# A change to a kernel

A Trainium2 kernel in raw Bass. Each change is traced through the code before it is run; then its result is given, and at the end why.

## The inputs

From the reference program:

~~~python
D_MODEL = 1024
BATCH = 1
SEQ = 512
DEPTH = 2
EPS = 1e-6
A_WIDTH = 256
A_GROUPS = 4
A_GROUP_DIM = A_WIDTH // A_GROUPS
A_CHUNK = 128
MLA_HEADS = 8
Q_LORA = 384
KV_LORA = 256
QK_NOPE = 64
QK_ROPE = 32
V_DIM = 64
QK_DIM = QK_NOPE + QK_ROPE
ROPE_THETA = 10000.0
Q_BLOCK = 128
POOL_WINDOWS = (2, 4, 8, 16)
C_WIDTH = 256
C_GROUP = C_WIDTH // len(POOL_WINDOWS)
N_BRANCH = 3
SPLITS = (A_WIDTH, 2 * A_WIDTH, 2 * A_WIDTH + Q_LORA, 2 * A_WIDTH + Q_LORA + KV_LORA,
          2 * A_WIDTH + Q_LORA + KV_LORA + QK_ROPE,
          2 * A_WIDTH + Q_LORA + KV_LORA + QK_ROPE + C_WIDTH)
IN_COLS = SPLITS[-1] + N_BRANCH * D_MODEL
PEER_HEADS = 8
N_KEYS = 128
N_EXPERTS = N_KEYS * N_KEYS
PEER_DKEY = 256
PEER_HALF = PEER_DKEY // 2
PEER_TOPK = 16
PEER_BLOCK = 128
kernel_name = "hybrid_gated_mixers_peer_trunk"
_drawn_inputs = setup_inputs
def setup_inputs(seed: int = 0) -> dict:
    key = jax.random.key(seed)
    ks = jax.random.split(key, 24)
    f32 = jnp.float32
    nrm = lambda k, shape, s: jax.random.normal(k, shape, f32) * s
    L, D = DEPTH, D_MODEL
    x = nrm(ks[0], (BATCH, SEQ, D), 1.0)
    c = nrm(ks[1], (BATCH, D), 1.0)
    offs = jax.random.randint(ks[2], (BATCH, 1), 0, 4096, dtype=jnp.int32)
    positions = (offs + jnp.arange(SEQ, dtype=jnp.int32)[None, :]).astype(jnp.int32)
    return {
        "x": x,
        "c": c,
        "positions": positions,
        "w_mod": nrm(ks[3], (L, D, 6 * D), 0.5 * D ** -0.5),
        "b_mod": nrm(ks[4], (L, 6 * D), 0.02),
        "w_in": nrm(ks[5], (L, D, IN_COLS), D ** -0.5),
        "w_s": nrm(ks[6], (L, A_GROUPS, A_CHUNK, A_CHUNK), A_CHUNK ** -0.5),
        "b_s": 1.0 + nrm(ks[7], (L, A_GROUPS, A_CHUNK), 0.02),
        "q_norm": 1.0 + nrm(ks[8], (L, Q_LORA), 0.02),
        "w_uq": nrm(ks[9], (L, Q_LORA, MLA_HEADS * QK_DIM), Q_LORA ** -0.5),
        "kv_norm": 1.0 + nrm(ks[10], (L, KV_LORA), 0.02),
        "w_ukv": nrm(ks[11], (L, KV_LORA, MLA_HEADS * (QK_NOPE + V_DIM)), KV_LORA ** -0.5),
        "w_pool": nrm(ks[12], (L, len(POOL_WINDOWS), C_GROUP, C_GROUP), C_GROUP ** -0.5),
        "pool_scale": 1.0 + nrm(ks[13], (L, C_WIDTH), 0.02),
        "w_a": nrm(ks[14], (L, A_WIDTH, D), A_WIDTH ** -0.5),
        "w_b": nrm(ks[15], (L, MLA_HEADS * V_DIM, D), (MLA_HEADS * V_DIM) ** -0.5),
        "w_c": nrm(ks[16], (L, C_WIDTH, D), C_WIDTH ** -0.5),
        "w_o": nrm(ks[17], (L, D, D), D ** -0.5),
        "w_pq": nrm(ks[18], (L, D, PEER_HEADS * PEER_DKEY), D ** -0.5),
        "sub_keys": nrm(ks[19], (L, PEER_HEADS, 2, N_KEYS, PEER_HALF), PEER_HALF ** -0.5),
        "u_tab": nrm(ks[20], (L, N_EXPERTS, D), D ** -0.5),
        "v_tab": nrm(ks[21], (L, N_EXPERTS, D), 0.5),
        "final_norm": 1.0 + nrm(ks[22], (D,), 0.02),
    }
def setup_inputs(seed=0):
    import zlib
    import numpy as np
    out = dict(_drawn_inputs(seed))
    spreads = {}
    factors = {'b_s': 7.287, 'q_norm': 8.0, 'kv_norm': 8.0, 'pool_scale': 6.129, 'final_norm': 2.831}
    for name, (base, spread) in spreads.items():
        noise = np.random.default_rng([zlib.crc32(name.encode()), seed]).standard_normal(out[name].shape)
        drawn = base * np.exp(spread * noise) if base else spread * noise
        out[name] = __import__('jax').numpy.asarray(drawn.astype(out[name].dtype))
    for name, factor in factors.items():
        out[name] = (out[name] * factor).astype(out[name].dtype)
    return out
~~~

## The kernel

This version passes the check below. Parts that the changes do not touch are left out, as marked.

~~~python
from concourse import bass, mybir
from concourse.alu_op_type import AluOpType as ALU
import numpy as np
ACT = mybir.ActivationFunctionType
AX = mybir.AxisListType.X
F32 = mybir.dt.float32
F32R = mybir.dt.float32r
I32 = mybir.dt.int32
U32 = mybir.dt.uint32
BF16 = mybir.dt.bfloat16
ds = bass.ds
P = 128
DEPTH = 2
D = 1024
KC = D // P
S = 512
TT = S // P
EPS = 1e-6
HEADS, NOPE, ROPE, VD = 8, 64, 32, 64
QK = NOPE + ROPE
HALF = ROPE // 2
Q_LORA, KV_LORA = 384, 256
# ... lines 23 to 28 stand in the diff
SD = DB * P
# ... lines 30 to 36 stand in the diff
QT = 4
QUADS = P // QT
N_MOD = 6 * KC
MOD_FIRST = 2 * KC
N_MODX = N_MOD - MOD_FIRST
N_IN = 36
# ... lines 43 to 63 stand in the diff
def order_of_panels():
    order = []
# ... lines 66 to 77 left out
def mixer_steps():
# ... lines 79 to 101 left out
    for two in ((("ya", 0), ("ya", 1)), (("ya", 2), ("ya", 3)), (("win", 0), ("win", 1)),
                (("pool", 0), ("pool", 1)), (("win", 2), ("win", 3)), (("pool", 2), ("pool", 3))):
# ... lines 104 to 121 left out
                steps.append(("y", rounded))
                rounded += 1
# ... lines 124 to 136 stand in the diff
assert QUADS_AT + PER_QUAD * QUADS == P
MADE_AT = {}
# ... lines 139 to 141 left out
MOD_AT = {30 + 6 * i: i for i in range(MOD_FIRST)}
Y_ORDER = (0, 1, 6, 7, 2, 3, 4, 5)
# ... lines 144 to 171 stand in the diff
    top_of = [nc.sbuf_base + -nc.sbuf_base % 32]
    def sb(name, shape, dt=F32, at=None):
        size = (2 if dt == BF16 else 4) * int(np.prod(shape[1:]))
        size += -size % 32
        off = top_of[0] if at is None else at
        if at is None:
            top_of[0] += size
        return nc.alloc_sbuf_tensor_at(name, shape, dt, offset=off)
    x_sb = sb("x_sb", [P, KC, S])
    mov_at = top_of[0]
    mov = sb("mov", [P, 2, KC, S], F32R)
# ... lines 183 to 188 left out
    fin = sb("fin", [P, KC])
    ident = sb("ident", [P, P])
# ... lines 191 to 201 stand in the diff
    pscale = sb("pscale", [P, 2])
    bn6 = sb("bn6", [P, TT, 6])
# ... lines 204 to 243 left out
    assert top_of[0] <= nc.sbuf_usable_end, top_of[0]
    top_of[0] = free
    hst = sb("hst", [P, 2, SD])
    topv = sb("topv", [P, TT, PH, TOPK])
    sel1 = sb("sel1", [P, TT, PH, TOPK])
# ... lines 249 to 257 stand in the diff
    htok_at = top_of[0]
    htok = sb("htok", [P, D])
    urow = sb("urow", [P, UR, D])
    act_in = sb("act_in", [P, SLOTS])
    aw = sb("aw", [P, SLOTS])
# ... lines 263 to 274 left out
    topc = sb("topc", [P, TT, TOPK])
# ... lines 276 to 280 left out
    top_of[0] = pick_at
# ... lines 282 to 287 left out
    top_of[0] = pick_at
# ... lines 289 to 303 left out
    ps = nc.alloc_psum_tensor("ps", [P, 8, S], F32)
    sem = nc.alloc_semaphore
# ... lines 306 to 312 left out
    c_ready, identr_made = sem("c_ready"), sem("identr_made")
# ... lines 314 to 317 left out
    t_ready, t_hi, mov_ready = sem("t_ready"), sem("t_hi"), sem("mov_ready")
# ... lines 319 to 329 left out
    gate_in = [sem(f"gate_in{i}") for i in range(6)]
    merged, merged_hi, merged_lo = sem("merged"), sem("merged_hi"), sem("merged_lo")
# ... lines 332 to 337 stand in the diff
        sem("htok_turned"), sem("htok_ready"), sem("idu_ready"), sem("idv_ready"))
    u_in = [sem(f"u_in{i}") for i in range(UR)]
    v_in = [sem(f"v_in{i}") for i in range(VR)]
    dot_done, aw_gelu, aw_ready, aw_turned = sem("dot_done"), sem("aw_gelu"), sem("aw_ready"), sem("aw_turned")
# ... lines 342 to 346 left out
    stage_out = [sem("stage_out0"), sem("stage_out1")]
# ... lines 348 to 352 left out
    dve_step, setup_step = sem("dve_step"), sem("setup_step")
    def raw_n(m):
        return RAW_OF[("m", m)] if m < M_T else N_HEAD + m - M_T
    def wait_raw(eng, l, m, more=0):
        n = raw_n(m)
        eng.wait_ge(raw_in[n % RAW], l * (16 * RAW_USES) + more * (16 // RAW) + 16 * (n // RAW + 1))
# ... lines 359 to 368 left out
    def gemm(pe, l, m, src=mov, more=0, more_half=0, rows=None, chunks=range(KC), cols=S):
# ... lines 370 to 372 left out
        for k in chunks:
# ... lines 374 to 378 left out
            mm = nc.tensor.matmul(o, w[:, 1, k], src[:, 0, k, :cols], start=False, stop=(k == KC - 1))
# ... lines 380 to 388 left out
    def sum_squares(pe, l, q, bank, first, last):
        pe.wait_ge(sq_ready, l * SQ_ALL + q + 1)
        mm = nc.tensor.matmul(ps[:, bank], ones[:], sq[:, q % 2], start=first, stop=last)
# ... lines 392 to 405 left out
    def settle(eng):
        eng.nop(nofuse=True)
# ... lines 408 to 473 left out
    def _(pool):
        pool.dma_start(c_act[:], c.to_broadcast([P, D])).then_inc(c_in, 16)
        pool.dma_start(pos_i[:], pos).then_inc(start_in, 16)
        pool.dma_start(frq[:], freq).then_inc(start_in, 16)
        pool.dma_start(fin[:], fin_gain).then_inc(start_in, 16)
# ... lines 479 to 485 left out
        nc.gpsimd.affine_select(out=ident[:], in_=ident[:], compare_op=ALU.not_equal, fill=1.0, base=0,
                                pattern=[[1, P]], channel_multiplier=-1)
        nc.gpsimd.affine_select(out=causal[:], in_=causal[:], compare_op=ALU.is_ge, fill=-1.0e30, base=0,
                                pattern=[[-1, P]], channel_multiplier=1)
# ... lines 490 to 495 stand in the diff
            pool.wait_ge(rope_made, 1)
# ... lines 497 to 499 left out
            pool.dma_start(pscale[:], one(pool_scale)).then_inc(params_in, 16)
            pool.dma_start(wpl[:].rearrange("p a b -> p (a b)"), one(w_pool)).then_inc(params_in, 16)
            pool.wait_ge(mov_ready, l * (3 * KC) + 2)
# ... lines 503 to 508 stand in the diff
                    settle(pool)
                    pool.dma_start(wsT[:].rearrange("p a b -> p (a b)"), one(w_sT)).then_inc(mid_in, 16)
                    pool.dma_start(bsb[:].rearrange("p a b -> p (a b)"),
                                   b_s[ds(l, 1)].to_broadcast([P, 4 * P])).then_inc(mid_in, 16)
# ... lines 513 to 531 left out
            pool.dma_start(keys[:].rearrange("p a b -> p (a b)"), one(keysT)).then_inc(keys_in, 16)
            def load_g(n):
                settle(pool)
                pool.dma_start(gt[:, n % 2].rearrange("p b a t -> p (b a t)"),
                               g_d[n].rearrange("p b x -> p (b x)")).then_inc(gt_in[n % 2], 16)
# ... lines 537 to 543 left out
            def gather_u(k):
                pool.wait_ge(dot_done, l * SLOTS + k + 1)
                settle(pool)
                pool.indirect_dma_start(urow[:, k % UR], None, u_rows,
                                        bass.IndirectOffsetOnAxis(idu[:, k:k + 1], 0)).then_inc(u_in[k % UR], 16)
            def gather_v(q):
                pool.wait_ge(quad_done, l * QUADS + q + 1)
                for j in range(QT):
                    slot = q % 2 * QT + j
# ... lines 553 to 589 stand in the diff
                pool.wait_ge(w_made, l * P + j + 1)
                if j + 4 < P:
                    load_h(j + 4)
                if j % AG == AG - 1 and j // AG + 2 < P // AG:
                    load_g(j // AG + 2)
# ... lines 595 to 598 left out
                if j == DOTS_V:
                    gather_v(0)
                    gather_v(1)
                    pool.wait_ge(dot_done, UR + l * SLOTS + SLOTS)
# ... lines 603 to 610 left out
    def _(pe):
        pe.wait_ge(consts_made, 2)
        pe.wait_ge(identr_made, 1)
        with pe.Fori(0, DEPTH) as l:
# ... lines 615 to 619 left out
            for kind, i in STEPS:
# ... lines 621 to 626 left out
                elif kind == "flip":
                    pe.wait_ge(*banked(FLIPPED[i], l))
                    pe.wait_ge(flip_used, 1 + l * N_FLIP + i)
                    for t in range(TT):
                        mm = nc.tensor.transpose(ps[:, 7, t * P:(t + 1) * P],
# ... lines 632 to 637 left out
                elif kind == "proj":
# ... lines 639 to 645 left out
                    w, ks, first, width = (uq, 3, 0, HEADS * QK) if i < TT else (ukv, 2, 3, HEADS * (NOPE + VD))
                    for c0 in range(0, width, S):
                        c1 = min(c0 + S, width)
                        for k in range(ks):
                            mm = nc.tensor.matmul(flat[:, c0:c1], lat[:, first + k, t * P:(t + 1) * P],
# ... lines 651 to 675 left out
                elif kind == "win":
# ... lines 677 to 681 left out
                    for n in range(TT):
                        o = ps[r0:r0 + 64, 4 + i % 2, n * P:(n + 1) * P]
                        mm = nc.tensor.matmul(o, zp[:, n, i * 64:(i + 1) * 64], band[:, i if n else 8 + i],
                                              start=True, stop=(n == 0))
                        if n:
                            mm = nc.tensor.matmul(o, zp[:, n - 1, i * 64:(i + 1) * 64], band[:, 4 + i],
                                                  start=False, stop=True)
                    mm.then_inc(side_ready, 1)
                elif kind == "pool":
# ... lines 691 to 694 left out
                    mm = nc.tensor.matmul(ps[r0:r0 + 64, 4 + i % 2], wpl[r0:r0 + 64, i // 2],
# ... lines 696 to 708 left out
                elif kind == "pt":
# ... lines 710 to 713 left out
                    for j in range(t + 1):
                        mm = nc.tensor.transpose(ps[:, 4 + i % 2, j * P:(j + 1) * P],
                                                 pr[:, i % 2, j * P:(j + 1) * P], ident[:])
                    mm.then_inc(pt_ready, 1)
                elif kind == "pv":
                    two, t = divmod(i, TT)
# ... lines 720 to 722 left out
                    for j in range(t + 1):
                        for b in range(2):
                            h = 2 * two + b
                            mm = nc.tensor.matmul(ps[64 * b:64 * b + 64, 6 + two % 2, t * P:(t + 1) * P],
# ... lines 727 to 733 left out
            for i in range(KC):
# ... lines 735 to 738 left out
                for n, k in enumerate(Y_ORDER):
                    if i == 0:
                        pe.wait_ge(mov_ready, l * 3 * KC + KC + n + 1)
                    b = (0, 0, 1, 1, 1, 1, 2, 2)[k]
                    first, last = k in (0, 2, 6), k in (1, 5, 7)
# ... lines 744 to 746 left out
                    mm = nc.tensor.matmul(o, w[:, 1, k], mov[:, 0, k], start=False, stop=last)
                mm.then_inc(gemm_done, 1)
            for i in range(KC):
                gemm(pe, l, M_WO + i, src=mrg, rows=(merged_lo, l * KC) if i == 0 else None)
                if i == 1:
                    pe.wait_ge(merged, l * KC + KC)
# ... lines 753 to 765 stand in the diff
                            pe.wait_ge(keys_in, l * 16 + 16)
                        pe.wait_ge(*banked(m - 2, l, two * (2 + T_U)))
                        pe.wait_ge(score_used, 1 + l * 2 * PH + two * 4 + (2 * h + side))
                        for t in range(TT):
                            mm = nc.tensor.matmul(ps[:, 2 + side, t * P:(t + 1) * P],
                                                  qh[:, side, t * P:(t + 1) * P],
# ... lines 772 to 801 stand in the diff
                        gemm(pe, l, M_G + jj, more=b * (2 * BLK_U), more_half=b * BLK_U, cols=SD)
                        pe.wait_ge(hot2_ready, l * N_G + b * (2 * BLK_U) + jj + 1)
                        pe.wait_ge(hot_ready, l * N_G + b * (2 * BLK_U) + jj + 1)
                        pe.wait_ge(stage_ready, 2 + l * N_G + b * (2 * BLK_U) + jj - 1)
                        for t in range(GT):
                            mm = nc.tensor.matmul(ps[:, 4 + 2 * (jj % 2) + t // 4, t % 4 * P:(t % 4 + 1) * P],
                                                  hot2[:, jj % 2, t], hotg[:, jj % 2, t], start=True, stop=True)
                        mm.then_inc(gmm_done, 1)
            experts(M_R2, REST // 4)
            pe.wait_ge(sel_act, l + 1)
            pe.wait_ge(stage_ready, 2 + l * N_G + N_G)
            def weigh(at, j, first=False, last=False):
                pe.wait_ge(lo_done, 1 + l * M_ALL + at + (M_V + j + 1))
                pe.wait_ge(w_ready, l * P + at + (j + 1))
                w = whl[:, (M_V + j) % RING]
                for half in range(2):
                    hi, lo = (w[:, b, 4 * half:4 * half + 4].rearrange("p k c -> p (k c)") for b in range(2))
                    for t in (1, 2, 0):
# ... lines 820 to 825 left out
                        mm = nc.tensor.matmul(o, glo, hi, start=False, stop=last)
# ... lines 827 to 829 left out
            def quad(it, s, first=False, last=False):
# ... lines 831 to 833 left out
                for half in range(2):
                    for j in range(QT):
                        mm = nc.tensor.matmul(ps[32 * j:32 * j + 32, 6 + half], wzs[:, s % 2, j],
# ... lines 837 to 861 left out
            for c in range(KC):
# ... lines 863 to 866 left out
                for t in range(TT):
                    mm = nc.tensor.transpose(ps[:, bank, t * P:(t + 1) * P], otok[:, t, c * P:(c + 1) * P], ident[:])
# ... lines 869 to 873 left out
    def _(act):
# ... lines 875 to 899 left out
        for l in range(DEPTH):
            act.wait_ge(consts_made, 2)
            norm_h(l, 0)
            for kind, i in STEPS:
# ... lines 904 to 929 left out
                elif kind == "flip":
# ... lines 931 to 934 left out
                    else:
                        dst, j = ((vg, i - 1), (zp, i - 3))[i > 2]
                        ins = nc.scalar.copy(dst[:, :, j * P:(j + 1) * P], tiles)
# ... lines 938 to 985 left out
            for i in range(KC):
# ... lines 987 to 990 left out
                nc.scalar.copy(mrg[:, 0, i], ytmp[:, i % 2]).then_inc(merged_hi, 1)
# ... lines 992 to 997 left out
            def post_u(a, m):
# ... lines 999 to 1003 left out
                settle(act)
                act.dma_start(h_d[a], hst[:, a % 2]).then_inc(h_out[a % 2], 16)
            for h in range(PH):
# ... lines 1007 to 1022 stand in the diff
                    one = hotg[:, e % 2, t]
                    ins = nc.scalar.activation(one, one, ACT.Copy, scale=gT[:, e * GT + t:e * GT + t + 1])
                ins.then_inc(hot_ready, 1)
            for n in range(REST):
                split_hi(act, l, M_R1 + n + LEAD)
                if n == REST - 1:
                    act.wait_ge(sel_dve, l + 1)
                    scale_hot(0)
# ... lines 1031 to 1038 stand in the diff
                    scale_hot(e + 1)
                post_u(A_G + e, M_G + e)
# ... lines 1041 to 1047 stand in the diff
                               ).then_inc(stage_ready, 1)
            def weight_hi(j):
# ... lines 1050 to 1052 left out
                nc.scalar.copy(wgthl[:, j % 2, 0], wgt[:, j % 2]).then_inc(w_hi, 1)
# ... lines 1054 to 1058 left out
            for j in range(P):
# ... lines 1060 to 1063 left out
                if j == AW_AT:
                    act.wait_ge(dot_done, UR + l * SLOTS + SLOTS)
                    nc.scalar.activation(aw[:], act_in[:], ACT.Gelu_apprx_tanh).then_inc(aw_gelu, 1)
            for half in range(2):
                for t in (2, 0):
                    if (half, t) == (1, 0):
                        act.wait_ge(gemm_done, 1 + l * M_ALL + M_ALL)
                    else:
                        act.wait_ge(v_done, l * (2 * DB - 1) + half * DB + (3, None, 2)[t])
                    nc.scalar.copy(otok[:, t, half * S:(half + 1) * S], ps[:, 2 * t + half]).then_inc(otok_act, 1)
        for q in range(KC):
            act.wait_ge(x_added, DEPTH * KC + q + 1)
            square(act, DEPTH, q, x_sb[:, q])
# ... lines 1077 to 1083 stand in the diff
        def first_columns(start, stop):
            for i in range(start, stop):
# ... lines 1086 to 1092 stand in the diff
        setup.link(last)
        magic, tau = 12582912.0, 2 * np.pi
        parts = [6.28125, 0.0019340515136718750]
        parts.append(tau - sum(parts))
        setup.link(nc.vector.tensor_scalar(turns[:], ang[:], 1.0 / tau, magic, ALU.mult, ALU.add))
# ... lines 1098 to 1108 left out
        def norm_h(l, which):
# ... lines 1110 to 1112 left out
            for c in range(KC + 1):
                if c < KC:
                    if c >= 2:
                        dve.wait_ge(mov_ready, l * 3 * KC + (0, 2 * KC)[which] + c - 1)
                    nc.vector.scalar_tensor_tensor(ht[:, c % 2], x_sb[:, c], mod[:, sc + c:sc + c + 1], root[:],
                                                   ALU.mult, ALU.mult).then_inc(t_ready, 1)
                if c:
                    n = which * KC + c - 1
                    dve.wait_ge(t_hi, l * 2 * KC + n + 1)
                    nc.vector.scalar_tensor_tensor(mov[:, 1, c - 1], ht[:, (c - 1) % 2],
                                                   mod[:, sh + c - 1:sh + c], mov[:, 0, c - 1].bitcast(F32),
                                                   ALU.add, ALU.subtract).then_inc(mov_ready, 1)
# ... lines 1125 to 1131 stand in the diff
            norm_h(l, 0)
            for kind, i in STEPS:
# ... lines 1134 to 1264 left out
            for i in range(KC):
# ... lines 1266 to 1274 left out
                for b in range(3):
                    last = nc.vector.scalar_tensor_tensor(
# ... lines 1277 to 1337 left out
            def pairs2():
                settle(dve)
                for t in range(TT):
                    last = nc.vector.max(topc[:, t, 8:], cand2[:, t])
                chain.link(last)
                settle(dve)
                for t in range(TT):
# ... lines 1345 to 1351 stand in the diff
            def key_of(h, side):
                e3 = eq[:].rearrange("p t k r -> p (t k) r")
                chain.link(nc.vector.tensor_tensor(
                    e3, abf[:, side].rearrange("p t k -> p (t k)").unsqueeze(2).to_broadcast([P, TT * TOPK, TOPK]),
                    iota[:, :TOPK].unsqueeze(1).to_broadcast([P, TT * TOPK, TOPK]), ALU.is_equal))
# ... lines 1357 to 1367 stand in the diff
                    if j == 3:
                        best(h, 1)
# ... lines 1370 to 1374 left out
                        pairs_at()
                    if j == 7:
# ... lines 1377 to 1405 stand in the diff
                dve.wait_ge(gmm_done, 2 + l * N_G + e - 1)
                nc.vector.tensor_tensor(hotg[:, e % 2], eight(sel1T[:, e * GT:(e + 1) * GT]), io, ALU.is_equal
                                        ).then_inc(hot1_ready, 1)
                nc.vector.tensor_tensor(hot2[:, e % 2], eight(sel2T[:, e * GT:(e + 1) * GT]), io, ALU.is_equal
                                        ).then_inc(hot2_ready, 1)
            for n in range(REST):
                if n >= 2:
# ... lines 1413 to 1423 stand in the diff
                                            lbase[:], None, ALU.add).then_inc(idv_ready, 1)
                dots(n)
            for e in range(N_G):
                if e + 1 < N_G:
# ... lines 1428 to 1430 left out
            def weight(j):
# ... lines 1432 to 1436 left out
                nc.vector.tensor_tensor(wgt[:, j % 2].rearrange("p (b t) -> p b t", t=TB),
                                        hin[:, j % 4].rearrange("p (b t) -> p b t", t=TB),
                                        gt[:, j // 4 % 2, :, j % 4], ALU.mult).then_inc(w_made, 1)
# ... lines 1440 to 1477 left out
            for half in range(2):
                dve.wait_ge(v_done, l * (2 * DB - 1) + half * DB + 1)
                nc.vector.tensor_copy(otok[:, 1, half * S:(half + 1) * S], ps[:, 2 + half]).then_inc(otok_dve, 1)
                dve.wait_ge(quad_done, 2 + l * QUADS + QUADS)
                nc.vector.tensor_copy(otok[:, DB, half * S:(half + 1) * S], ps[:, 6 + half]).then_inc(otok_dve, 1)
            chain.link(nc.vector.tensor_scalar(lbase[:], lbase[:], float(N_EXP), None, ALU.add))
            for c in range(KC):
                dve.wait_ge(otok_turned, l * KC + c + 1)
# ... lines 1486 to 1495 stand in the diff
            nc.vector.scalar_tensor_tensor(x_sb[:, c], x_sb[:, c], fin[:, c:c + 1], root[:], ALU.mult, ALU.mult
                                           ).then_inc(out_ready, 1)
# ... lines 1498 to 1516 left out
def kernel(**inputs):
# ... lines 1518 to 1523 left out
    at = np.cumsum([0, 256, 256, Q_LORA, KV_LORA, ROPE, 256, 3 * D])
# ... lines 1525 to 1527 left out
    host = {
# ... lines 1529 to 1550 left out
        "v_tab": a["v_tab"].reshape(L * P, P, D),
        "fin_gain": _columns(a["final_norm"]),
    }
    nc = bacc.Bacc("TRN2", target_bir_lowering=False, num_devices=1)
# ... lines 1555 to 1561 stand in the diff
~~~

## The check

Each version is built for the chip and then run in the instruction-level simulator with its race detector on. The run must end, and the outputs must be finite and agree with the reference within bounds. A version can fail by a data race, a semaphore race, a deadlock, NaN or inf, wrong values, a read of memory that it has not written, or a refusal by the build. The simulator fills memory that was never written with NaN and refuses most reads of bytes that still belong to an earlier tile.

## Change 1, to the kernel above

~~~diff
--- before.py
+++ after.py
@@ -23,6 +23,7 @@
 WINDOWS = (2, 4, 8, 16)
 SCALE = 1.0 / float(np.sqrt(QK))
 NEG = -3.0e38
+MAGIC = 12582912.0
 PH, TOPK, NKEYS = 8, 16, 128
 TB = 32
 DB = 3
@@ -30,7 +31,7 @@
 NTB = SD // TB
 AG = 4
 GT = 8
-N_G = SD // GT
+N_G = (DB - 1) * P // GT
 SLOTS = PH * TOPK
 N_EXP = NKEYS * NKEYS
 UR, VR = 6, 8
@@ -43,21 +44,24 @@
 P_KR, P_ZV, P_ZU, P_ZP, P_GATE = 5, 6, 8, 10, 12
 FLIPPED = (P_KR, P_ZV, P_ZV + 1, P_ZP, P_ZP + 1)
 N_FLIP = len(FLIPPED)
-T_U = 8
+T_U = 10
 N_T = PH * (2 + T_U)
 REST = 8
 BLK_U = 4
+OH = SD - P
+TS = DB - 1
+N_OH = OH // TB
 M_ABC = N_IN
 M_WO = M_ABC + KC
 M_T = M_WO + KC
 M_R1 = M_T + N_T
 M_G = M_R1 + REST
-M_R2 = M_G + NTB * BLK_U
+M_R2 = M_G + N_G
 M_V = M_R2 + REST
 M_ALL = M_V + P
 A_R1 = PH * T_U
 A_G = A_R1 + REST
-A_R2 = A_G + NTB * BLK_U
+A_R2 = A_G + N_G
 N_BANKED = M_V // 2
 RAW, RING = 4, 4
 LEAD = 2
@@ -124,13 +128,16 @@
     steps.append(("y", rounded))
     assert p == N_IN and rounded == KC - 1
     return steps
-LATE_U = 2 * REST + NTB * BLK_U
-DOTS_V = 24
+LATE_U = 2 * REST + N_G
+DOTS_H = (0, 0, 0, 0, 0, 0, 0, 0, 0, 1, 1, 2)
+DOTS_A = sum(DOTS_H) * (PH - 1)
+DOTS_V = 21
 DOTS = [0, 0] + [2] * (REST - 2) + [1, 2] * (N_G // 2) + [2] * (REST - 2) + [0, 0] + [1, 1, 2] * (DOTS_V // 3)
+assert len(DOTS_H) == 2 + T_U
 def unit(u):
     return u // 8 * 2 + u % 2, u // 2 % TT
 def dots_by(p):
-    return sum(DOTS[:p + 1])
+    return DOTS_A + sum(DOTS[:p + 1])
 assert dots_by(LATE_U + DOTS_V - 1) == SLOTS
 SEL_AT = 5
 AW_AT, QUADS_AT, PER_QUAD = 25, 32, 3
@@ -144,28 +151,14 @@
 STEPS = mixer_steps()
 HALVED = {i for kind, i in STEPS if kind == "half"}
 class Chain:
-    def __init__(self, eng, sem, per_layer):
-        self.eng, self.sem, self.per_layer = eng, sem, per_layer
-        self.layer, self.base, self.n = 0, 0, 0
-    def start(self, layer):
-        self.layer, self.base, self.n = layer * self.per_layer, 0, 0
-    def mark(self, ins):
+    def __init__(self, eng, sem):
+        self.eng, self.sem, self.n = eng, sem, 0
+    def link(self, ins):
         ins.then_inc(self.sem, 1)
         self.n += 1
-    def wait(self):
-        self.eng.wait_ge(self.sem, self.layer + self.base + self.n)
-    def link(self, ins):
-        self.mark(ins)
-        self.wait()
-    def enter(self, i, count):
-        self.outer, self.inner, self.count = self.base, self.n, count
-        self.base, self.n = i * count + (self.base + self.n), 0
-    def leave(self, times):
-        assert self.n == self.count, (self.n, self.count)
-        self.base, self.n = self.outer, self.inner + times * self.count
-DVE_CHAIN = 266
+        self.eng.wait_ge(self.sem, self.n)
 def build_trunk(nc, xT, c, pos, freq, bands, w_mod, b_mod, w_in, w_sT, b_s, qkv_gain, w_uq, w_ukv,
-                w_pool, pool_scale, w_abc, w_o, w_pq, keysT, uT_tab, u_rows, v_tab, fin_gain, out, dve_chain):
+                w_pool, pool_scale, w_abc, w_o, w_pq, keysT, uT_tab, u_rows, v_tab, fin_gain, out):
     gate_d = nc.dram_tensor("gate_spill", [3 * KC, P, S], F32, kind="Internal").ap()
     h_d = nc.dram_tensor("expert_spill", [P, P, SD], F32, kind="Internal").ap()
     g_d = nc.dram_tensor("weight_spill", [P // AG, P, NTB, AG * TB], F32, kind="Internal").ap()
@@ -191,11 +184,14 @@
     identr = sb("identr", [P, P], F32R)
     lbase = sb("lbase", [P, 1])
     ones = sb("ones", [P, P])
+    causal_at = top_of[0]
     causal = sb("causal", [P, P])
+    zero = sb("zero", [P, P], at=causal_at)
     ident16 = sb("ident16", [P, P], BF16)
     causal16 = sb("causal16", [P, P], BF16)
     iota = sb("iota", [P, P])
     eps = sb("eps", [P, 1])
+    tokat = sb("tokat", [P, 1])
     cos = sb("cos", [P, TT, HALF])
     sin = sb("sin", [P, TT, HALF])
     gain = sb("gain", [P, 5])
@@ -249,9 +245,11 @@
     sel2 = sb("sel2", [P, TT, PH, TOPK])
     den = sb("den", [P, TT * PH])
     dinv = sb("dinv", [P, TT * PH])
-    sel1T = sb("sel1T", [P, S])
-    sel2T = sb("sel2T", [P, S])
-    gT = sb("gT", [P, SD])
+    sel1T = sb("sel1T", [P, SD])
+    sel2T = sb("sel2T", [P, SD])
+    gT = sb("gT", [P, OH])
+    place = sb("place", [P, 3, TOPK])
+    idg = sb("idg", [P, SLOTS], U32)
     idf = sb("idf", [P, 2, P])
     idu = sb("idu", [P, SLOTS], U32)
     idv = sb("idv", [P, QUADS, QT], U32)
@@ -332,6 +330,8 @@
     score_ready, score_used = sem("score_ready"), sem("score_used")
     h_out = [sem("h_out0"), sem("h_out1")]
     g_sub, g_exp, g_norm = sem("g_sub"), sem("g_exp"), sem("g_norm")
+    idg_ready, sc_out, zero_out, zero_made = sem("idg_ready"), sem("sc_out"), sem("zero_out"), sem("zero_made")
+    tokat_made = sem("tokat_made")
     sel_turned, sel_act, sel_dve = sem("sel_turned"), sem("sel_act"), sem("sel_dve")
     hot1_ready, hot2_ready = sem("hot1_ready"), sem("hot2_ready")
     htok_turned, htok_ready, idu_ready, idv_ready = (
@@ -490,6 +490,9 @@
         nc.gpsimd.iota(iota[:], [[1, P]], base=0, channel_multiplier=0,
                        allow_small_or_imprecise_dtypes=True).then_inc(consts_made, 1)
         pool.wait_ge(consts_made, 2)
+        for q in range(P // TB):
+            nc.gpsimd.iota(tokat[q * TB:(q + 1) * TB], [[1, 1]], base=(N_OH + q) * AG * TB, channel_multiplier=1,
+                           allow_small_or_imprecise_dtypes=True).then_inc(tokat_made, 1)
         for half in range(2):
             pool.dma_start(g_d[half, 0:1, 0, :16], ones[0:1, :16]).then_inc(stage_out[half], 16)
         for l in range(DEPTH):
@@ -503,6 +506,14 @@
             settle(pool)
             pool.dma_start(uq[:].rearrange("p a b -> p (a b)"), one(w_uq)).then_inc(params_in, 16)
             pool.dma_start(ukv[:].rearrange("p a b -> p (a b)"), one(w_ukv)).then_inc(params_in, 16)
+            if l == 0:
+                pool.wait_ge(identr_made, 1)
+                pool.wait_ge(tokat_made, P // TB)
+                nc.gpsimd.memset(zero[:], 0.0).then_inc(zero_made, 1)
+                pool.wait_ge(zero_made, 1)
+            for b in range(N_OH, NTB):
+                pool.dma_start(g_d[:, :, b].rearrange("a p x -> p a x"),
+                               zero[:].unsqueeze(1).to_broadcast([P, P // AG, P])).then_inc(zero_out, 16)
             for j in range(3 * KC):
                 if j == 0:
                     pool.wait_ge(proj_ready, l * 2 * TT + 2 * TT)
@@ -553,37 +564,56 @@
                     settle(pool)
                     pool.indirect_dma_start(vrow[:, slot], None, v_tab.rearrange("a p d -> (a p) d"),
                                             bass.IndirectOffsetOnAxis(idv[:, q, j:j + 1], 0)).then_inc(v_in[slot], 16)
-            pool.wait_ge(idu_ready, l + 1)
-            for k in range(UR):
-                gather_u(k)
+            def scatter(h):
+                pool.wait_ge(idg_ready, l * PH + h + 1)
+                pool.wait_ge(g_norm, l * PH + h + 1)
+                pool.wait_ge(sc_out, l * (16 * SLOTS) + 16 * TOPK * h)
+                for k in range(h * TOPK, (h + 1) * TOPK):
+                    settle(pool)
+                    pool.indirect_dma_start(g_d.rearrange("a p b (x o) -> (a p b x) o", o=1),
+                                            bass.IndirectOffsetOnAxis(idg[:, k:k + 1], 0),
+                                            topv[:, TS].rearrange("p h k -> p (h k)")[:, k:k + 1], None,
+                                            compute_op=ALU.add).then_inc(sc_out, 16)
+            pool.wait_ge(zero_out, (l + 1) * (16 * (NTB - N_OH)))
+            for h in range(PH):
+                pool.wait_ge(idu_ready, l * PH + h + 1)
+                if h == 0:
+                    for k in range(UR):
+                        gather_u(k)
+                scatter(h)
+                if h + 1 < PH:
+                    for k in range(h * sum(DOTS_H), (h + 1) * sum(DOTS_H)):
+                        gather_u(k + UR)
             for n in range(LATE_U):
-                for k in range(dots_by(n - 1) if n else 0, dots_by(n)):
+                for k in range(dots_by(n - 1) if n else DOTS_A, dots_by(n)):
                     if k + UR < SLOTS:
                         gather_u(k + UR)
                 b = n - REST
-                if 0 <= b < NTB * BLK_U and b % BLK_U == BLK_U - 1:
+                if b == 0:
+                    pool.wait_ge(sc_out, (l + 1) * (16 * SLOTS))
+                if 0 <= b < N_G and b % BLK_U == BLK_U - 1:
                     b //= BLK_U
                     pool.wait_ge(stage_ready, 2 + l * N_G + b * BLK_U + BLK_U)
                     settle(pool)
                     to, tile = g_d[:, :, b].rearrange("a p x -> p a x"), stage[:, b % 2].rearrange("p (g a) t -> p g (a t)", a=AG)
-                    if b == NTB - 1:
+                    if b == N_OH - 1:
                         pool.dma_start(to[:, :2], tile[:, :2]).then_inc(head_out, 16)
                         to, tile = to[:, 2:], tile[:, 2:]
                     pool.dma_start(to, tile).then_inc(stage_out[b % 2], 16)
-                r = n - REST - NTB * BLK_U
+                r = n - REST - N_G
                 if r == 0:
                     for a in range(4):
                         pool.wait_ge(h_out[a % 2], 16 + l * (8 * P) + 16 * (a // 2 + 1))
                         load_h(a)
                 if r == 1:
-                    pool.wait_ge(stage_out[0], 16 + l * (8 * NTB) + 8 * NTB)
-                    pool.wait_ge(stage_out[1], 16 + l * (8 * NTB) + 8 * NTB - 16)
+                    pool.wait_ge(stage_out[0], 16 + l * (8 * N_OH) + 8 * N_OH)
+                    pool.wait_ge(stage_out[1], 16 + l * (8 * N_OH) + 8 * N_OH - 16)
                     pool.wait_ge(head_out, l * 16 + 16)
                     load_g(0)
                     load_g(1)
             for half in range(2):
                 pool.wait_ge(h_out[half], 16 + l * (8 * P) + 8 * P)
-            pool.wait_ge(stage_out[1], 16 + l * (8 * NTB) + 8 * NTB)
+            pool.wait_ge(stage_out[1], 16 + l * (8 * N_OH) + 8 * N_OH)
             pool.wait_ge(gemm_done, 1 + l * M_ALL + M_V)
             pool.wait_ge(idv_ready, l + 1)
             for j in range(P):
@@ -753,13 +783,20 @@
             pe.wait_ge(sq_used, 1 + l * SQ_ALL + SQ_H2 + KC - 1)
             nc.tensor.matmul(ps[:, 2], ones[:], root[:], start=True, stop=False)
             sum_squares(pe, l, SQ_H2 + KC - 1, 2, False, True)
-            settle(pe)
-            with pe.Fori(0, PH // 2) as two:
+            def turn_rows():
+                for c in range(KC):
+                    o = ps[:, 4 + c // 4, c % 4 * P:(c % 4 + 1) * P]
+                    nc.tensor.matmul(o, mov[:, 0, c, SD:], identr[:], start=True, stop=False)
+                    mm = nc.tensor.matmul(o, mov[:, 1, c, SD:], identr[:], start=False, stop=True)
+                mm.then_inc(htok_turned, 1)
+            def two_heads(two, first=False):
                 for n in range(2 * (2 + T_U)):
                     h, j = divmod(n, 2 + T_U)
                     m = M_T + n
                     gemm(pe, l, m, more=two * (2 * (2 + T_U)), more_half=two * (2 + T_U),
-                         rows=None if n else (mov_ready, l * 3 * KC + 2 * KC), cols=S if j < 2 else SD)
+                         rows=(mov_ready, l * 3 * KC + 2 * KC) if first and n == 0 else None, cols=S if j < 2 else SD)
+                    if first and n == 1:
+                        turn_rows()
                     if j in (2, 3):
                         side = j - 2
                         if n == 2:
@@ -772,30 +809,30 @@
                                                   keys[:, ds(two * 4 + (2 * h + side), 1)].rearrange("p o k -> p (o k)"),
                                                   start=True, stop=True)
                         mm.then_inc(score_ready, 1)
+            two_heads(0, first=True)
+            settle(pe)
+            with pe.Fori(1, PH // 2) as two:
+                two_heads(two)
             def experts(first_m, times):
                 settle(pe)
                 with pe.Fori(0, times) as i:
                     for j in range(4):
                         gemm(pe, l, first_m + j, more=i * 4, more_half=i * 2, cols=SD)
-            for c in range(KC):
-                o = ps[:, 4 + c // 4, c % 4 * P:(c % 4 + 1) * P]
-                nc.tensor.matmul(o, mov[:, 0, c, SD:], identr[:], start=True, stop=False)
-                mm = nc.tensor.matmul(o, mov[:, 1, c, SD:], identr[:], start=False, stop=True)
-            mm.then_inc(htok_turned, 1)
             for n in range(REST):
                 gemm(pe, l, M_R1 + n, cols=SD)
                 if n == SEL_AT:
                     pe.wait_ge(htok_ready, l + 1)
                     pe.wait_ge(score_used, 1 + l * 2 * PH + 2 * PH)
-                    pe.wait_ge(g_norm, l + 1)
+                    pe.wait_ge(g_norm, l * PH + PH)
+                    pe.wait_ge(idg_ready, l * PH + PH)
                     for b, src in ((2, sel1), (3, sel2), (4, topv)):
-                        for t in range(TT if b < 4 else DB):
-                            mm = nc.tensor.transpose(ps[:, b, t * P:(t + 1) * P],
+                        for at, t in enumerate((0, 1, DB) if b < 4 else (0, 1)):
+                            mm = nc.tensor.transpose(ps[:, b, at * P:(at + 1) * P],
                                                      src[:, t].rearrange("p h k -> p (h k)"), ident[:])
                     mm.then_inc(sel_turned, 1)
             pe.wait_ge(sel_dve, l + 1)
             settle(pe)
-            with pe.Fori(0, NTB // 2) as b:
+            with pe.Fori(0, N_OH // 2) as b:
                 for half in range(2):
                     for j in range(BLK_U):
                         jj = half * BLK_U + j
@@ -1007,16 +1044,18 @@
                 for j in range(2 + T_U):
                     m = M_T + h * (2 + T_U) + j
                     split_hi(act, l, m + LEAD)
+                    if j == 9:
+                        act.wait_ge(g_sub, l * PH + h + 1)
+                        nc.scalar.activation(topv[:, :, h], topv[:, :, h], ACT.Exp).then_inc(g_exp, 1)
+                    if h == 0 and j == 4:
+                        act.wait_ge(htok_turned, l + 1)
+                        nc.scalar.copy(htok[:], ps[:, 4:6].rearrange("p b c -> p (b c)")).then_inc(htok_ready, 1)
                     if j < 2:
                         act.wait_ge(gemm_done, 1 + l * M_ALL + m + 1)
                         act.wait_ge(score_ready, 1 + l * 2 * PH + h * 2)
                         nc.scalar.copy(qh[:, j], ps[:, m % 2]).then_inc(bank_free[m % 2], 1)
                     else:
                         post_u(h * T_U + j - 2, m)
-            act.wait_ge(g_sub, l + 1)
-            nc.scalar.activation(topv[:], topv[:], ACT.Exp).then_inc(g_exp, 1)
-            act.wait_ge(htok_turned, l + 1)
-            nc.scalar.copy(htok[:], ps[:, 4:6].rearrange("p b c -> p (b c)")).then_inc(htok_ready, 1)
             def scale_hot(e):
                 act.wait_ge(hot1_ready, l * N_G + e + 1)
                 for t in range(GT):
@@ -1031,8 +1070,8 @@
                 post_u(A_R1 + n, M_R1 + n)
                 if n == SEL_AT:
                     act.wait_ge(sel_turned, l + 1)
-                    nc.scalar.copy(sel1T[:], ps[:, 2])
-                    nc.scalar.copy(sel2T[:], ps[:, 3]).then_inc(sel_act, 1)
+                    nc.scalar.copy(sel1T[:], ps[:, 2, :SD])
+                    nc.scalar.copy(sel2T[:], ps[:, 3, :SD]).then_inc(sel_act, 1)
             for e in range(N_G):
                 split_hi(act, l, M_G + e + LEAD)
                 if e + 1 < N_G:
@@ -1041,7 +1080,7 @@
                 act.wait_ge(gmm_done, 2 + l * N_G + e + 1)
                 if e % BLK_U == 0:
                     b = e // BLK_U
-                    act.wait_ge(stage_out[b % 2], 16 + l * (8 * NTB) + 16 * (b // 2))
+                    act.wait_ge(stage_out[b % 2], 16 + l * (8 * N_OH) + 16 * (b // 2))
                 bank, at = 4 + 2 * (e % 2), e % BLK_U * GT
                 nc.scalar.copy(stage[:, e // BLK_U % 2, :, at:at + GT],
                                ps[:, bank:bank + 2].rearrange("p b (t a) -> p a (b t)", a=P)
@@ -1077,7 +1116,7 @@
         take_root(act, DEPTH, 0, D)
     @block.vector
     def _(dve):
-        chain = Chain(dve, dve_step, dve_chain)
+        chain = Chain(dve, dve_step)
         dve.wait_ge(c_ready, 1)
         nc.vector.tensor_tensor(c_act[:], c_act[:], c_sig[:], ALU.mult).then_inc(c_ready, 1)
         dve.wait_ge(c_ready, 2)
@@ -1086,7 +1125,7 @@
                 dve.wait_ge(mod0_in[i % 4], 16 * (i // 4 + 1))
                 mod_column(mod[:, i:i + 1], mod0[:, i % 4], mod0_done)
         dve.wait_ge(start_in, 16 * N_START)
-        setup = Chain(dve, setup_step, 0)
+        setup = Chain(dve, setup_step)
         setup.link(nc.vector.tensor_copy(pos_f[:], pos_i[:]))
         for t in range(TT):
             last = nc.vector.tensor_scalar(ang[:, t], frq[:], pos_f[:, t:t + 1], None, ALU.mult)
@@ -1125,7 +1164,6 @@
                 if not which and c in (1, KC):
                     split_lo(dve, l, c // KC)
         for l in range(DEPTH):
-            chain.start(l)
             dve.wait_ge(bias_in, l * 16 + 16)
             chain.link(nc.vector.tensor_tensor(mod[:, :MOD_FIRST], mod[:, :MOD_FIRST], bmod[:, :MOD_FIRST], ALU.add))
             chain.link(nc.vector.tensor_scalar(mod[:, KC:2 * KC], mod[:, KC:2 * KC], 1.0, None, ALU.add))
@@ -1345,7 +1383,8 @@
                     last = nc.vector.max_index(posu[:, t, 8:], topc[:, t, 8:], cand2[:, t])
                 chain.link(last)
             def places(h):
-                nc.vector.tensor_copy(topv[:, :, h], topc[:])
+                nc.vector.tensor_tensor(topv[:, :, h], topc[:], topc[:, :, 0:1].to_broadcast([P, TT, TOPK]), ALU.subtract
+                                        ).then_inc(g_sub, 1)
                 nc.vector.tensor_single_scalar(abu[:, 0], posu[:], 4, ALU.logical_shift_right)
                 chain.link(nc.vector.tensor_single_scalar(abu[:, 1], posu[:], 15, ALU.bitwise_and))
                 chain.link(nc.vector.tensor_copy(abf[:], abu[:]))
@@ -1357,11 +1396,46 @@
                 chain.link(nc.vector.tensor_tensor(
                     eq[:], eq[:], i12[:, :, side].unsqueeze(2).to_broadcast([P, TT, TOPK, TOPK]), ALU.mult))
                 chain.link(nc.vector.tensor_reduce((sel1, sel2)[side][:, :, h], eq[:], AX, ALU.add))
+            def shares(h):
+                dve.wait_ge(g_exp, l * PH + h + 1)
+                sums, share = den[:, h * TT:(h + 1) * TT], topv[:, :, h]
+                chain.link(nc.vector.tensor_reduce(sums, share, AX, ALU.add))
+                chain.link(nc.vector.reciprocal(dinv[:, h * TT:(h + 1) * TT], sums))
+                nc.vector.tensor_tensor(share, share, dinv[:, h * TT:(h + 1) * TT].unsqueeze(2).to_broadcast([P, TT, TOPK]),
+                                        ALU.mult).then_inc(g_norm, 1)
+            def chosen(h):
+                hs = slice(h * TOPK, (h + 1) * TOPK)
+                first, second = sel1[:, TS, h], sel2[:, TS, h]
+                nc.vector.scalar_tensor_tensor(idf[:, 0, hs], sel1[:, DB, h], float(NKEYS), sel2[:, DB, h], ALU.mult, ALU.add)
+                nc.vector.scalar_tensor_tensor(place[:, 1], second, float(NTB * AG), first, ALU.mult, ALU.add)
+                chain.link(nc.vector.tensor_scalar(place[:, 0], first, -1.5, 0.25, ALU.add, ALU.mult))
+                nc.vector.tensor_scalar(idu[:, hs], idf[:, 0, hs], lbase[:], None, ALU.add).then_inc(idu_ready, 1)
+                chain.link(nc.vector.tensor_scalar(place[:, 0], place[:, 0], MAGIC, MAGIC, ALU.add, ALU.subtract))
+                chain.link(nc.vector.scalar_tensor_tensor(place[:, 2], place[:, 0], float(P * NTB * AG - AG), place[:, 1],
+                                                          ALU.mult, ALU.add))
+                if l == 0 and h == 0:
+                    dve.wait_ge(tokat_made, P // TB)
+                nc.vector.tensor_scalar(idg[:, hs], place[:, 2], float(TB), tokat[:], ALU.mult, ALU.add
+                                        ).then_inc(idg_ready, 1)
+            def dots_between(k0, k1):
+                for k in range(k0, k1):
+                    if k == 0:
+                        dve.wait_ge(htok_ready, l + 1)
+                    dve.wait_ge(u_in[k % UR], l * 16 * len(range(k % UR, SLOTS, UR)) + 16 * (k // UR + 1))
+                    nc.vector.tensor_tensor_reduce(urow[:, k % UR], urow[:, k % UR], htok[:], 1.0, 0.0, ALU.mult, ALU.add,
+                                                   act_in[:, k:k + 1]).then_inc(dot_done, 1)
             for h in range(PH):
                 for j in range(2 + T_U):
                     split_lo(dve, l, M_T + h * (2 + T_U) + j + LEAD)
                     if j < 2 and h:
                         key_of(h - 1, j)
+                    if j == 1 and h:
+                        chosen(h - 1)
+                    if j == 10:
+                        shares(h)
+                    if h:
+                        at = (h - 1) * sum(DOTS_H)
+                        dots_between(at + sum(DOTS_H[:j]), at + sum(DOTS_H[:j + 1]))
                     if j == 2:
                         best(h, 0)
                         rest(0)
@@ -1377,29 +1451,13 @@
                         pairs2()
                     if j == 8:
                         places(h)
-            t3 = topv[:].rearrange("p t h k -> p (t h) k")
-            chain.link(nc.vector.tensor_copy(den[:], t3[:, :, 0]))
-            nc.vector.tensor_tensor(t3, t3, den[:].unsqueeze(2).to_broadcast([P, TT * PH, TOPK]), ALU.subtract
-                                    ).then_inc(g_sub, 1)
             key_of(PH - 1, 0)
             split_lo(dve, l, M_R1 + LEAD)
             key_of(PH - 1, 1)
-            chain.link(nc.vector.scalar_tensor_tensor(idf[:, 0], sel1[:, DB].rearrange("p h k -> p (h k)"), float(NKEYS),
-                                                      sel2[:, DB].rearrange("p h k -> p (h k)"), ALU.mult, ALU.add))
-            nc.vector.tensor_scalar(idu[:], idf[:, 0], lbase[:], None, ALU.add).then_inc(idu_ready, 1)
+            chosen(PH - 1)
             split_lo(dve, l, M_R1 + 1 + LEAD)
-            dve.wait_ge(g_exp, l + 1)
-            chain.link(nc.vector.tensor_reduce(den[:], t3, AX, ALU.add))
-            chain.link(nc.vector.reciprocal(dinv[:], den[:]))
-            nc.vector.tensor_tensor(t3, t3, dinv[:].unsqueeze(2).to_broadcast([P, TT * PH, TOPK]), ALU.mult
-                                    ).then_inc(g_norm, 1)
             def dots(n):
-                for k in range(dots_by(n - 1) if n else 0, dots_by(n)):
-                    if k == 0:
-                        dve.wait_ge(htok_ready, l + 1)
-                    dve.wait_ge(u_in[k % UR], l * 16 * len(range(k % UR, SLOTS, UR)) + 16 * (k // UR + 1))
-                    nc.vector.tensor_tensor_reduce(urow[:, k % UR], urow[:, k % UR], htok[:], 1.0, 0.0, ALU.mult, ALU.add,
-                                                   act_in[:, k:k + 1]).then_inc(dot_done, 1)
+                dots_between(dots_by(n - 1) if n else DOTS_A, dots_by(n))
             eight = lambda x: x.unsqueeze(2).to_broadcast([P, GT, P])
             io = iota[:].unsqueeze(1).to_broadcast([P, GT, P])
             def hot(e):
@@ -1413,11 +1471,11 @@
                     split_lo(dve, l, M_R1 + n + LEAD)
                 if n == SEL_AT + 1:
                     dve.wait_ge(sel_turned, l + 1)
-                    nc.vector.tensor_copy(gT[:], ps[:, 4, :SD]).then_inc(sel_dve, 1)
+                    nc.vector.tensor_copy(gT[:], ps[:, 4, :OH]).then_inc(sel_dve, 1)
                     dve.wait_ge(sel_dve, l + 1)
                     dve.wait_ge(sel_act, l + 1)
                     hot(0)
-                    chain.link(nc.vector.scalar_tensor_tensor(idf[:, 1], sel1T[:, SD:], float(NKEYS), sel2T[:, SD:],
+                    chain.link(nc.vector.scalar_tensor_tensor(idf[:, 1], sel1T[:, OH:], float(NKEYS), sel2T[:, OH:],
                                                               ALU.mult, ALU.add))
                     nc.vector.tensor_scalar(idv[:].rearrange("p i j -> p j i"),
                                             idf[:, 1].rearrange("p (j i) -> p j i", j=QT),
@@ -1486,10 +1544,6 @@
                 bank = c % 4 * 2 + c // 4
                 nc.vector.scalar_tensor_tensor(x_sb[:, c], ps[:, bank], mod[:, 5 * KC + c:5 * KC + c + 1], x_sb[:, c],
                                                ALU.mult, ALU.add).then_inc(x_added, 1)
-            if dve_chain:
-                assert chain.n == dve_chain, chain.n
-            else:
-                print("dve chain", chain.n)
         rstd(dve, DEPTH, 0)
         dve.wait_ge(rstd_ready, DEPTH * 4 + 1)
         for c in range(KC):
@@ -1555,7 +1609,7 @@
     args = {k: nc.dram_tensor(f"in_{k}", v.shape, mybir.dt.from_np(v.dtype), kind="ExternalInput").ap()
             for k, v in host.items()}
     args["out"] = nc.dram_tensor("out_x", (P, KC, S), F32, kind="ExternalOutput").ap()
-    build_trunk(nc, dve_chain=DVE_CHAIN, **args)
+    build_trunk(nc, **args)
     r = run_bass_kernel_spmd(nc, [{f"in_{k}": v for k, v in host.items()}], core_ids=[0])
     got = r.results[0]["out_x"]
     return np.ascontiguousarray(got.transpose(1, 0, 2).reshape(D, S).T)[None]
~~~

### Trace

1. Hunks in order.
- Constants: `MAGIC`; `N_G` 48→32; `T_U` 8→10; `OH`=256, `TS`=2, `N_OH`=8; `M_R2`, `A_R2`.
- Dot schedule: `DOTS_H`, `DOTS_A`, `DOTS_V` 24→21. `Chain` loses `start`, `mark`, `wait`, `enter` and `leave`.
- SBUF: `zero` laid over `causal`; `tokat`, `place`, `idg` new; `sel1T`, `sel2T`, `gT` shrink. New semaphores `idg_ready`, `sc_out`, `zero_out`, `zero_made`, `tokat_made`.
- Pool: iota into `tokat`, memset of `zero`, zero DMAs into `g_d` blocks 8..11, `scatter`, earlier `gather_u`, stage writes cut to 8 blocks.
- PE: `turn_rows` moved into head 0 (banks 4, 5), two heads peeled, Fori 1..3, transposes of tiles 0, 1, 3.
- ACT: Exp per head at j=9, `htok` copy at h=0, j=4.
- DVE: subtraction inside `places`, then `shares`, `chosen`, `dots_between`.

2. Counts. `N_T` = 8·12 = 96; 96+8+32+8 = 144, and before it was 80+8+48+8 = 144, so `M_V` and `M_ALL` are unchanged. U units: 80+8+32+8 = 128. One trip of two heads is 24 gemms, divisible by RAW, RING and 2, so `more` = 24·two and `more_half` = 12·two keep the slots. Fori(0, 4) times 8 gives 32 = `N_G`.

3. Dots. `DOTS_A` = 4·7 = 28. `DOTS` has 2+6+32+6+2+21 = 69 entries = `LATE_U` 48 + 21, summing to 12+48+12+28 = 100. 128 = SLOTS, so the assert holds. The ACT wait for all dots stands at j=25, past the 21 late steps.

4. `g_d` address. The index is `32*(place0*(P*NTB*AG-AG) + second*48 + first) + tokat`. For first=4q+r, (4q+r−1.5)/4 lies at q−.375, −.125, +.125 or +.375, so adding and subtracting `MAGIC` gives q. Then −4q·32 + first·32 = r·32, plus q·128·1536 and second·1536. That matches [a, p, b, (a_in t)]. The maximum is below 6.3M, exact in fp32. Does `tokat` give (8+q)·128 + t? `base=(N_OH+q)*AG*TB` with the channel counted inside the slice gives it: partition 33 yields 9·128+1. Tokens 256..383 are tile `TS`=2, which supplies `sel1[:, TS]` and `topv[:, TS]`.

5. Can two accumulating scatters touch one word? The DMA page warns that an accumulate beside another to the same bytes loses one. Within one DMA the 128 partitions are 128 tokens, hence distinct words. Within a head, the 16 pairs of one token are distinct pairs. Two heads can choose the same pair, and `pool.wait_ge(sc_out, l*(16*SLOTS)+16*TOPK*h)` waits for every earlier scatter in full. For h=1 it is 256, the total of all 16, so partial counts cannot satisfy it. Actual addresses do not collide; a detector that took the indirect range as the whole tensor would object, but no printed line shows that.

6. Zeroing. `zero_out` is awaited at 64 and 128, each the full total of issued DMAs. In layer 1 the zero DMAs must follow layer 0's reads of `g_d`: Pool has passed `w_made` for all 128 steps, and each `w_made` consumes a loaded `gt`. Stage writes cover b=0..7 and the scatters b=8..11; Pool also waits for all of `sc_out` at b==0, before any `load_g`. The first-touch writes at block 0 do not meet the scatters.

7. `zero` over `causal`. Pool waits `identr_made` first, then memsets, then waits `zero_made` before the DMA. Who copies `causal` into `causal16`, and whether that precedes `identr_made`, is in lines left out. `causal16` exists separately, so the reuse is plausible; it is not judged further.

8. Shares. `places(h)` at j=8 subtracts `topc[:, :, 0:1]`, the maximum, and increments `g_sub`. `pairs2` linked its `topc` writes beforehand. ACT j=9 waits l·8+h+1; DVE j=10 waits `g_exp` at the same number, reduces, takes the reciprocal (both linked), multiplies and increments `g_norm`. ACT issues `split_hi` for j=9 before its wait, and DVE j=8 needs only the split of j=8, so there is no cycle. Head 7 has j=10 too, giving `g_norm` = 8 for PE's wait.

9. `chosen`. `idf` and `place[:, 1]` go unmarked before a linked `place[:, 0]`; DVE is strict FIFO and the link waits on the last, so later readers come after another completed DVE instruction. `place0`→`place2`→`idg` are linked. Slices are [P,16]; scalars `lbase[:]` and `tokat[:]` are [P,1]. `tokat_made` ≥ 4 is waited on at first use. `key_of` ended in a link, so `sel1` and `sel2` are current.

10. Gather cycle? Pool h=0: `idu_ready` 1, six gathers, `scatter(0)` needing `g_norm` 1 (already from head 0), then `gather_u(6..9)`, needing dots 0..3, made by DVE in head 1 at j=9, 10, 11 from the six resident rows. Pool h=1 needs `idu_ready` 2 at DVE head 2, j=1, reached without more gathers. Head 2 takes k=4..7, gathered already. Last trip: h=6 gathers k=30..33, head 7 uses 24..27. Pool h has index columns through 4h+9, below 16(h+1). Afterwards dots start at 28, with rows 28..33 present. No cycle appears.

11. Early `htok`. `turn_rows` at n=1 follows the gemm with `rows=(mov_ready, ...)` on all rows, so `mov` is complete. Banks 4 and 5 carry nothing in the heads (gemms use banks 0/1, scores 2/3). ACT reads after `htok_turned`; the bank 4 transpose waits `htok_ready`, and DVE waits it at k=0. `htok` and `urow` are allocated in sequence ahead of `topc`; what else is placed at `htok_at` is not printed.

12. Selection. Tiles 0, 1, 3 land in columns 0..383 of banks 2 and 3; `sel1T[:, OH:]` is tile 3, 128 wide, for `idv`. `gT` takes 256 columns, and `e*GT+t` reaches 255. PE waits `idg_ready` 8, which follows the last `sel1` and `sel2` writes.

13. Stage counts: each parity gets 4 DMAs, 64 per layer = 8·`N_OH`; block 7 has its head on `head_out`. The `16*(b//2)` wait of ACT fits. At r==1, three of parity 1 plus `head_out` cover groups 0 and 1.

14. Chain: the DVE layer loop is a Python range, so a running `n` is the true total. SBUF: −1536 bytes for the transposed tensors, +512+192+32, so the layout that holds the transposed tensors shrinks. `topv` and `idg` are rewritten in layer 1 only after `gt` loads, which follow the full `sc_out` wait.

15. Weighing: no printed line gives a certain fault. The riskiest access is the accumulating scatter into `g_d`, closed by the `sc_out` wait per head and distinct pairs within a head. What remains is how unordered scatters within a head are judged (a race), and unseen placements around `htok_at` and `causal`. The forecast is a pass.

Verdict before the run: it passes the check (chance of passing: 73 in 100).

### Result

The version passed the check.

## Why change 1 passed

A near version failed with a data race:

~~~text
RaceCondition: Serialization hazard (Pool instruction with Q7 core 0 writing SBUF partitions 32-47 then Pool instruction with Q7 core 2 writing SBUF partitions 32-47): the earlier instruction is Pool instruction #20 and engine Pool is only synchronized with Pool instructions through #18 when the current instruction issues; two Q7 cores both reading, or both writing, the same 16 SBUF partitions at the same time can corrupt data and hang the Pool engine (seen on trn2 hardware). Make the Pool engine wait for the earlier instruction's completion before it issues the current one.
Earlier instruction:
[cut]
~~~

From that version to this one:

~~~diff
--- before.py
+++ after.py
@@ -509,4 +509,5 @@
             if l == 0:
                 pool.wait_ge(identr_made, 1)
+                pool.wait_ge(tokat_made, P // TB)
                 nc.gpsimd.memset(zero[:], 0.0).then_inc(zero_made, 1)
                 pool.wait_ge(zero_made, 1)
~~~

The case turns on the Pool partition rule given in the message: two Q7 cores must not both write the same 16 SBUF partitions at once. Pool order alone does not prevent it, and the GPSIMD page also says consecutive Pool instructions are no barrier between cores.

The change adds four iotas into `tokat[q * TB:(q + 1) * TB]`, then `nc.gpsimd.memset(zero[:], 0.0)`. Cores are counted from the operand's start partition. The iota for q=1 starts at 32, so core 0 writes partitions 32-47. The memset starts at 0, so core 2 writes 32-47. The buffers differ, yet the partitions are the same.

The near version lacked only `pool.wait_ge(tokat_made, P // TB)` before the memset. Its message names exactly that pattern: core 0, then core 2, both writing 32-47, with the earlier one #20 and Pool synchronized only through #18. #20 is likely the q=1 iota and the later instruction the memset; the later one is cut off. `pool.wait_ge(consts_made, 2)` stands before the iotas and does not cover them, and `identr_made` did not close the gap in that run.

With the wait, 128/32 = 4 increments must arrive, one per iota, so all four have completed before the memset is issued. The iotas write disjoint 32-partition slices, so they do not meet one another.

The trace in hindsight. The forecast was right, but the decisive place was never examined. Step 9 mentions only the DVE use ("`tokat_made` ≥ 4 is waited on at first use"); the Pool wait of the same value before the memset goes unread. Step 7 treats the memset only as an overlay of `causal`. Step 15 names the accumulating scatter as riskiest, while the near version broke at the iota and memset pair. Recounted: 69 entries summing to 100, 28 + 100 = 128, and 64 zeroing increments per layer. Steps 7 and 11 rest on left-out lines: the `causal16` copy, and the placements around `htok_at`. The pass settles for the simulator the doubt in steps 5 and 15 about scatters within a head, and both placements; it settles nothing about the chip.

To carry over. When a change adds Pool compute instructions whose operands start at different partitions, map each one's Q7 cores from its own start partition, and look for a completion wait between neighbours in which different cores touch the same 16 partitions, even in different buffers.
